# A change to a kernel

A Trainium2 kernel in raw Bass. Each change is traced through the code before it is run; then its result is given, and at the end why.

## The inputs

From the reference program:

~~~python
D_MODEL = 1024
BATCH = 1
SEQ = 256
DEPTH = 2
HEAD_DIM = 64
A_HEADS = 6
A_KV_HEADS = 2
A_GROUP = A_HEADS // A_KV_HEADS
A_WIDTH = A_HEADS * HEAD_DIM
CMP_BLOCK = 32
CMP_STRIDE = 16
SEL_BLOCK = 64
N_SELECT = 16
WINDOW = 512
NSA_Q_BLOCK = 64
FORCE = 1e4
B_HEADS = 4
B_WIDTH = B_HEADS * HEAD_DIM
CONV_K = 4
MLSTM_CHUNK = 64
C_HEADS = 6
C_NOPE = 64
C_ROPE = 32
C_V = 64
C_WIDTH = C_HEADS * C_V
Q_RANK = 192
KV_RANK = 128
ROPE_THETA = 10000.0
ATTN_Q_BLOCK = 128
D_MIX = A_WIDTH + B_WIDTH + C_WIDTH
REL_BUCKETS = 32
REL_MAX_DIST = 128
N_GROUPS = 4
EXPERTS_PER_GROUP = 8
N_EXPERTS = N_GROUPS * EXPERTS_PER_GROUP
TOP_K_INNER = 2
D_EXPERT = 256
EPS = 1e-6
NEG = -1e30
IN_SPLITS = (A_WIDTH, 3 * 2 * A_KV_HEADS * HEAD_DIM, 3 * A_HEADS,
             2 * B_WIDTH, B_WIDTH, 2 * B_HEADS, B_WIDTH,
             Q_RANK, KV_RANK, C_ROPE)
D_IN = 384 + 768 + 18 + 512 + 256 + 8 + 256 + 192 + 128 + 32
kernel_name = 'hybrid_nsa_mlstm_mla_hmoe'
~~~

The reference program's inputs, by name, type and shape:

~~~text
x: float32 [1, 256, 1024]
positions: int32 [1, 256]
rel_bias: float32 [32, 6]
norm1_g: float32 [2, 1024]
w_in: float32 [2, 1024, 2554]
nsa_cmp_pe: float32 [2, 2, 32, 64]
nsa_cmp_w1: float32 [2, 2, 32, 64, 64]
nsa_cmp_w2: float32 [2, 2, 64, 64]
nsa_q_norm: float32 [2, 64]
nsa_k_norm: float32 [2, 64]
nsa_out_norm: float32 [2, 384]
mlstm_conv: float32 [2, 4, 512]
mlstm_i_bias: float32 [2, 4]
mlstm_f_bias: float32 [2, 4]
mlstm_out_norm: float32 [2, 256]
mla_q_a_norm: float32 [2, 192]
mla_w_uq: float32 [2, 192, 576]
mla_kv_a_norm: float32 [2, 128]
mla_w_ukv: float32 [2, 128, 768]
mla_qk_norm: float32 [2, 2, 96]
mla_out_norm: float32 [2, 384]
w_out: float32 [2, 1024, 1024]
norm2_g: float32 [2, 1024]
moe_w_group: float32 [2, 1024, 4]
moe_b_group: float32 [2, 4]
moe_w_expert: float32 [2, 1024, 32]
moe_b_expert: float32 [2, 32]
moe_w_gate: float32 [2, 32, 1024, 256]
moe_w_up: float32 [2, 32, 1024, 256]
moe_w_down: float32 [2, 32, 256, 1024]
~~~

## The kernel

This version passes the check below. Parts that the changes do not touch are left out, as marked.

~~~python
from contextlib import ExitStack
import concourse.bass as bass
from concourse import mybir
ALU = mybir.AluOpType
ACT = mybir.ActivationFunctionType
AX = mybir.AxisListType
F32 = mybir.dt.float32
I32 = mybir.dt.int32
U32 = mybir.dt.uint32
P = 128
D = 1024
KM = D // P
SEQ = 256
CH = SEQ // P
DEPTH = 2
HD = 64
AH, AKV = 6, 2
AG = AH // AKV
AW = AH * HD
BH = 4
BW = BH * HD
CHD = 6
NOPE, ROPE = 64, 32
QK = NOPE + ROPE
QR, KVR = 192, 128
QRC = QR // 2
CMP_L, CMP_S = 32, 16
NCMP = (SEQ - CMP_L) // CMP_S + 1
CONV_K = 4
NG, EPG = 4, 8
NE = NG * EPG
FE = 256
NSLOT = 2 * SEQ
WIN = 128
EPS = 1e-6
NEG = -1e30
LOWEST = -3.0e38
BIASW = 384
C_KV, C_GATE, C_BQK, C_BV = AW, 1152, 1170, 1682
O_BV = C_BV - 512
O_IF, O_O, O_DQ = O_BV + BW, O_BV + BW + 8, O_BV + 2 * BW + 8
O_DKV, O_KR, PROJ = O_DQ + QR, O_DQ + QR + KVR, O_DQ + QR + KVR + ROPE
W_IN_ITEMS = [(0, 512), (512, 1170), (1170, 1682), (1682, 2194), (2194, 2554)]
SLOT = KM * 768
NSLOTS = 3
N_ITEMS = len(W_IN_ITEMS) + 2 + NE
E0 = N_ITEMS - NE
ITEM_DMAS = [1, 1, 3, 1, 1, 1, 1] + [3] * NE
C128 = [("ident", 128), ("flip", 128), ("before", 128), ("causal", 256), ("after", 256), ("iota", 512),
        ("inv_freq", 16), ("row_ok", 1), ("head_block", 6)]
C128_AT = {}
# ... lines 52 to 56 left out
BANK_USES = (
# ... lines 58 to 68 left out
N_GROUPS_ATT = 9
def group_uses():
    uses = []
    for s in range(N_GROUPS_ATT + 2):
        if s < N_GROUPS_ATT:
            uses += [(f"LA{s}", 2 * (s % 2)), (f"LB{s}", 2 * (s % 2) + 1)]
        if 1 <= s <= N_GROUPS_ATT:
            uses += [(f"PA{s - 1}", 4), (f"PB{s - 1}", 5)]
        if s >= 2:
            uses += [(f"O{s - 2}", 6 + s % 2)]
    return uses
# ... lines 80 to 84 left out
PER_BANK = [sum(b == k for _, b in BANK_USES) for k in range(8)]
USE = {}
# ... lines 87 to 89 left out
def landed_at(item):
    s = item % NSLOTS
    return s, 16 * sum(ITEM_DMAS[j] for j in range(s, item + 1, NSLOTS))
LANDED_PER_LAYER = [16 * sum(ITEM_DMAS[s::NSLOTS]) for s in range(NSLOTS)]
def trunk(nc, t, out):
    x_in, positions, rel_bias = t["x"], t["positions"], t["rel_bias"]
    ctx = ExitStack()
    with ctx:
        def sb(name, shape, dt=F32):
            return ctx.enter_context(nc.sbuf_tensor(name, shape, dt))
        waits_passed = ctx.enter_context(nc.semaphore("waits_passed"))
        def settle(eng):
            eng.sem_inc(waits_passed, 1)
        class Signal:
            def __init__(self, name, per, credit=0):
                self.sem = ctx.enter_context(nc.semaphore(name))
                self.per, self.credit = per, credit
            def at(self, lay, k):
                return lay * self.per + (k + self.credit)
# ... lines 109 to 111 left out
        ident = cst[:, 0:128]
        def const(name):
            a, w = C128_AT[name]
            return cst[:, a:a + w]
        ones = sb("ones", [P, P])
# ... lines 117 to 143 left out
        arena = sb("arena", [P, 24200])
        at = [0]
        def carve(*shape, parts=P, start=None):
            n = 1
            for s in shape:
                n *= s
            a = at[0] if start is None else start
            if start is None:
                at[0] = a + n
            v = arena[0:parts, a:a + n]
            if len(shape) == 1:
                return v
            names = "abcde"[:len(shape)]
            kw = {names[i]: shape[i] for i in range(len(shape))}
            return v.rearrange(f"p ({' '.join(names)}) -> p {' '.join(names)}", **kw)
# ... lines 159 to 163 left out
        LP = [carve(768, start=xT_at), carve(768, start=xT_at + 768)]
# ... lines 165 to 188 left out
        PT = [carve(6, P, start=pt_at), carve(6, P, start=pt_at + 768)]
# ... lines 190 to 204 left out
        at[0] = moe_at
        xs = carve(KM, NSLOT + WIN)
        ysT = carve(KM, NSLOT + WIN)
        ys = carve(4, D, start=moe_at)
        S = carve(CH, NSLOT)
        tmpS = carve(NSLOT)
        Cw = carve(CH, NSLOT)
        tmpC = carve(NSLOT)
        cwT = carve(4, SEQ)
        xw = [carve(KM, WIN) for _ in range(3)]
        sg = carve(FE)
        h = carve(FE)
        hT = carve(2, WIN)
        rl = carve(CH, NG + NE)
        pg = carve(CH, 8)
# ... lines 220 to 225 left out
        base = carve(CH, NE)
        cnt = carve(NE)
        offs = carve(NE)
        junk = carve(NE)
        assert max(at[0], arena_att) <= 24200, (at[0], arena_att)
        i8g = sb("i8g", [P, CH, 8], U32)
        i8e = sb("i8e", [P, CH, 8], U32)
        offs_i = sb("offs_i", [1, NE], I32)
        pos_i = sb("pos_i", [P, CH], I32)
        PS = ctx.enter_context(nc.psum_tensor("PS", [P, 8, 512], F32))
        bias_rows = nc.dram_tensor("bias_rows", [AH, 512], F32, kind="Internal").ap()
        filled = [Signal(f"bank{b}_filled", PER_BANK[b]) for b in range(8)]
        evacuated = [Signal(f"bank{b}_evacuated", PER_BANK[b], credit=1) for b in range(8)]
        landed = [ctx.enter_context(nc.semaphore(f"slot{s}_landed")) for s in range(NSLOTS)]
        n_att_dmas, n_moe_dmas = 19, 5
        att_params = ctx.enter_context(nc.semaphore("att_params"))
        moe_params = ctx.enter_context(nc.semaphore("moe_params"))
        setup_dma = ctx.enter_context(nc.semaphore("setup_dma"))
        bias_dma = ctx.enter_context(nc.semaphore("bias_dma"))
        setup_mem = ctx.enter_context(nc.semaphore("setup_mem"))
        pe_setup = ctx.enter_context(nc.semaphore("pe_setup"))
        vec_setup = ctx.enter_context(nc.semaphore("vec_setup"))
        angles_ready = ctx.enter_context(nc.semaphore("angles_ready"))
        act_setup = ctx.enter_context(nc.semaphore("act_setup"))
        vec_step = ctx.enter_context(nc.semaphore("vec_step"))
        act_step = ctx.enter_context(nc.semaphore("act_step"))
        pool_step = ctx.enter_context(nc.semaphore("pool_step"))
        out_dma = ctx.enter_context(nc.semaphore("out_dma"))
# ... lines 254 to 300 left out
        S_ready = Signal("S_ready", 1)
        cw_ready = Signal("cw_ready", 1)
        xs_pad = Signal("xs_pad", 1)
        xw_ready = Signal("xw_ready", NE)
        gu_done = Signal("gu_done", NE, credit=3)
        sg_ready = Signal("sg_ready", NE)
        h_ready = Signal("h_ready", NE, credit=1)
        hT_full = Signal("hT_full", NE)
        hT_ready = Signal("hT_ready", NE, credit=1)
        y_full = Signal("y_full", NE, credit=NE)
        y_stored = Signal("y_stored", NE, credit=1)
        credited = [s for s in [*evacuated, gu_done, h_ready, hT_ready, y_full, y_stored]]
        def is_filled(lay, use):
            b, k = USE[use]
            return filled[b].sem, filled[b].at(lay, k)
        def is_evacuated(lay, use):
            b, k = USE[use]
            return evacuated[b].sem, evacuated[b].at(lay, k)
        def is_free(lay, use):
            b, k = USE[use]
            return evacuated[b].sem, evacuated[b].at(lay, k - 1)
        def bank(use):
            return PS[:, USE[use][0], :]
        def has_landed(lay, item, extra=0):
            s, v = landed_at(item)
            return landed[s], lay * LANDED_PER_LAYER[s] + v + extra
        def w_in_view(item):
            a, b = W_IN_ITEMS[item]
            return ring[:, item % NSLOTS, 0:KM * (b - a)].rearrange("p (m n) -> p m n", m=KM)
        w_cmp1 = ring[:, 2, KM * 512:KM * 512 + 2 * 16 * HD].rearrange("p (s j f) -> p s j f", s=2, j=16)
        def w_out_view(half):
            return ring[:, (5 + half) % NSLOTS, 0:KM * 512].rearrange("p (m n) -> p m n", m=KM)
        def w_gu(s):
            return ring[:, s, 0:KM * 2 * FE].rearrange("p (g m f) -> p g m f", g=2, m=KM)
        def w_dn(s):
            return ring[:, s, KM * 2 * FE:SLOT].rearrange("p (f d) -> p f d", f=2)
        SETUP_LOADS = 6
        PHASE_SETUP = 16 * SETUP_LOADS
        block = ctx.enter_context(nc.Block())
        @block.sync
        def _(sp):
            sp.dma_start(x[:, :, :], x_in.rearrange("b (c p) d -> p (b c) d", c=CH)).then_inc(setup_dma, 16)
            sp.dma_start(cst[:, :], t["c128"]).then_inc(setup_dma, 16)
            sp.dma_start(sel4[:, :], t["c4"]).then_inc(setup_dma, 16)
            sp.dma_start(arena[0:32, 0:AH], rel_bias).then_inc(setup_dma, 16)
            sp.dma_start(arena[0:33, 8:520], t["c33"]).then_inc(setup_dma, 16)
            sp.dma_start(pos_i[:, :], positions.rearrange("b (c p) -> p (b c)", c=CH),
                         allow_slow_non_contiguous=True).then_inc(setup_dma, 16)
            def load_expert(lay, e, s):
                q = lay * NE + e
                sp.dma_start(w_gu(s)[:, 0], t["moe_w_gate"].rearrange("l e (p m) f -> (l e) p m f", m=KM)[q])\
                    .then_inc(landed[s], 16)
                sp.dma_start(w_gu(s)[:, 1], t["moe_w_up"].rearrange("l e (p m) f -> (l e) p m f", m=KM)[q])\
                    .then_inc(landed[s], 16)
                sp.dma_start(w_dn(s), t["moe_w_down"].rearrange("l e (p m) d -> (l e) p m d", m=2)[q])\
                    .then_inc(landed[s], 16)
            with sp.Fori(0, DEPTH) as lay:
                used = [(y_full.sem, y_full.at(lay, -2)), (y_full.sem, y_full.at(lay, -1)),
                        (y_full.sem, y_full.at(lay, 0)),
                        is_filled(lay, "T0c1"), is_filled(lay, "T1b")]
                for i, (a, b) in enumerate(W_IN_ITEMS):
                    sp.wait_ge(*used[i])
                    src = t["w_in"].rearrange("l (p m) n -> l p m n", m=KM)[lay][:, :, a:b]
                    sp.dma_start(w_in_view(i), src).then_inc(landed[i % NSLOTS], 16)
                    if i == 2:
                        src = t["nsa_cmp_w1"].rearrange("l s (j b) d f -> l s (b d) j f", b=2)[lay]
                        for k in range(2):
                            sp.dma_start(w_cmp1[:, k], src[k]).then_inc(landed[2], 16)
                for half in range(2):
                    sp.wait_ge(*is_filled(lay, ["hid", "T3c1"][half]))
                    src = t["w_out"].rearrange("l (p m) n -> l p m n", m=KM)[lay][:, :, 512 * half:512 * half + 512]
                    sp.dma_start(w_out_view(half), src).then_inc(landed[(5 + half) % NSLOTS], 16)
                for e, use in enumerate(["T4c1", "wo10", "wo11"]):
                    sp.wait_ge(*is_filled(lay, use))
                    load_expert(lay, e, (E0 + e) % NSLOTS)
                with sp.Fori(0, 9) as it:
                    for u in range(3):
                        e = it * 3 + (3 + u)
                        sp.wait_ge(y_full.sem, y_full.at(lay, e - 2))
                        load_expert(lay, e, (E0 + 3 + u) % NSLOTS)
                for e in (30, 31):
                    sp.wait_ge(y_full.sem, y_full.at(lay, e - 2))
                    load_expert(lay, e, (E0 + e) % NSLOTS)
            sp.wait_ge(x_new.sem, x_new.at(DEPTH - 1, 1))
            sp.dma_start(out.rearrange("b (c p) d -> p (b c) d", c=CH), x[:, :, :]).then_inc(out_dma, 16)
            sp.wait_ge(out_dma, 16)
        @block.gpsimd
        def _(pool):
            for s in credited:
                pool.sem_inc(s.sem, s.credit)
            n = [0]
            def link(ins):
                n[0] += 1
                ins.then_inc(pool_step, 1)
                pool.wait_ge(pool_step, n[0])
            def att_load(l):
                def go(dst, src):
                    pool.dma_start(dst, src, allow_slow_non_contiguous=True).then_inc(att_params, 16)
                go(g1[:, :], t["norm1_g"].rearrange("l (p m) -> l p m", m=KM)[l])
                go(gq[:, :], t["nsa_q_norm"].unsqueeze(2)[l])
                go(gk[:, :], t["nsa_k_norm"].unsqueeze(2)[l])
                go(rows[0:16, :], t["mlstm_conv"].rearrange("l j (k c) -> l (j k) c", c=P)[l])
# ... lines 403 to 418 left out
            def moe_load(l):
                def go(dst, src):
                    pool.dma_start(dst, src, allow_slow_non_contiguous=True).then_inc(moe_params, 16)
                go(g2[:, :], t["norm2_g"].rearrange("l (p m) -> l p m", m=KM)[l])
                go(w_rout[:, :, 0:NG], t["moe_w_group"].rearrange("l (p m) n -> l p m n", m=KM)[l])
                go(w_rout[:, :, NG:], t["moe_w_expert"].rearrange("l (p m) n -> l p m n", m=KM)[l])
                go(b_rout[:, 0:NG], t["moe_b_group"].unsqueeze(1)[l].broadcast_to([P, NG]))
                go(b_rout[:, NG:], t["moe_b_expert"].unsqueeze(1)[l].broadcast_to([P, NE]))
# ... lines 427 to 438 left out
            with pool.Fori(0, DEPTH) as lay:
# ... lines 440 to 452 left out
                link(pool.memset(xs[:, :, NSLOT:], 0.0))
                pool.memset(ysT[:, :, NSLOT:], 0.0).then_inc(xs_pad.sem, 1)
                pool.wait_ge(w_ready.sem, w_ready.at(lay, 1))
                settle(pool)
                for c in range(CH):
                    link(pool.tensor_scalar(tmpC, const("iota"), st[:, 128 + 2 * c:129 + 2 * c],
                                            st[:, 132 + 2 * c:133 + 2 * c], ALU.is_equal, ALU.mult))
                    link(pool.tensor_scalar(Cw[:, c, :], const("iota"), st[:, 129 + 2 * c:130 + 2 * c],
                                            st[:, 133 + 2 * c:134 + 2 * c], ALU.is_equal, ALU.mult))
# ... lines 462 to 471 left out
        def _(pe):
# ... lines 473 to 482 left out
            with pe.Fori(0, DEPTH) as lay:
                def free(use):
                    pe.wait_ge(*is_free(lay, use))
                def fill(ins, use):
                    ins.then_inc(filled[USE[use][0]].sem, 1)
                def turn_tokens(prefix):
                    for i in range(4):
                        use = f"{prefix}{i}"
                        free(use)
                        for k in range(2):
                            for c in range(CH):
                                a = k * SEQ + c * P
                                m = pe.transpose(bank(use)[:, a:a + P], xn[:, c, 2 * i + k, :], ident)
                        fill(m, use)
# ... lines 497 to 500 left out
                def project(use, item, a, b, c, at0=0):
                    w = w_in_view(item)
                    o = W_IN_ITEMS[item][0]
                    for m in range(KM):
                        ins = pe.matmul(bank(use)[:, at0:at0 + b - a], xT[:, m, c * P:(c + 1) * P],
                                        w[:, m, a - o:b - o], start=(m == 0), stop=(m == KM - 1))
                    return ins
# ... lines 508 to 689 left out
                def operands(g, k):
                    hh = 2 * (g % 3) + k
                    if g < 6:
                        b = g // 3
                        return qT[:, hh, :], kT[:, b, hh // AG, :]
                    return mqT[:, hh, :], mkT[:, hh, :]
                def values(g, k, c):
                    hh = 2 * (g % 3) + k
                    if g < 6:
                        a = C_KV + (g // 3 + 1) * 256 + 128 + (hh // AG) * HD
                        return proj[:, c, a:a + HD]
                    return vC[:, c, hh, :]
# ... lines 702 to 717 left out
                def turn_weights(g):
                    pe.wait_ge(p_exp.sem, p_exp.at(lay, g + 1))
                    free(f"PA{g}")
                    for i in range(4):
                        m = pe.transpose(bank(f"PA{g}")[:, i * P:(i + 1) * P],
                                         LP[g % 2][:, 256 + i * P:256 + (i + 1) * P], ident)
                    fill(m, f"PA{g}")
                    free(f"PB{g}")
                    for i in range(2):
                        m = pe.transpose(bank(f"PB{g}")[:, i * P:(i + 1) * P], LP[g % 2][:, i * P:(i + 1) * P], ident)
                    fill(m, f"PB{g}")
                def weighted(g):
                    pe.wait_ge(*is_evacuated(lay, f"PA{g}"))
                    pe.wait_ge(*is_evacuated(lay, f"PB{g}"))
                    free(f"O{g}")
                    for c in range(CH):
                        for k in range(2):
                            o = bank(f"O{g}")[:, (c * 2 + k) * HD:(c * 2 + k + 1) * HD]
                            for s in range(c + 1):
                                i = 4 + k if c == 0 else 2 * k + s
                                m = pe.matmul(o, PT[g % 2][:, i, :], values(g, k, s), start=(s == 0), stop=(s == c))
                    fill(m, f"O{g}")
# ... lines 740 to 779 left out
                o = bank("rank")
                pe.matmul(o[:, 0:NE], const("before"), ind[:, 0, :], start=True, stop=True)
                pe.matmul(o[:, NE:2 * NE], ones[:, :], ind[:, 0, :], start=True, stop=False)
                pe.matmul(o[:, NE:2 * NE], const("before"), ind[:, 1, :], start=False, stop=True)
                pe.matmul(o[:, 2 * NE:3 * NE], ones[:, :], ind[:, 0, :], start=True, stop=False)
                fill(pe.matmul(o[:, 2 * NE:3 * NE], ones[:, :], ind[:, 1, :], start=False, stop=True), "rank")
                pe.wait_ge(S_ready.sem, S_ready.at(lay, 1))
                for mm in range(KM):
                    free(f"xs{mm}")
                    for c in range(CH):
                        m = pe.matmul(bank(f"xs{mm}"), xn[:, c, mm, :], S[:, c, :], start=(c == 0), stop=(c == 1))
                    fill(m, f"xs{mm}")
                for mm in range(KM):
                    pe.wait_ge(*is_evacuated(lay, f"xs{mm}"))
                def gate_up(e, u, ms):
                    s = (E0 + u) % NSLOTS
                    for m in ms:
                        ins = pe.matmul(PS[:, u % 3, :], xw[u % 3][:, m, :], w_gu(s)[:, :, m, :],
                                        start=(m == 0), stop=(m == KM - 1))
                    return ins
                def turn_h(e):
                    pe.wait_ge(h_ready.sem, h_ready.at(lay, e + 1))
                    pe.wait_ge(hT_ready.sem, hT_ready.at(lay, e))
                    for f in range(2):
                        m = pe.transpose(PS[:, 3, f * P:(f + 1) * P], h[:, f:FE:2], ident)
                    m.then_inc(hT_full.sem, 1)
                def down(e, u):
                    s = (E0 + u) % NSLOTS
                    pe.wait_ge(hT_ready.sem, hT_ready.at(lay, e + 1))
                    pe.wait_ge(y_stored.sem, y_stored.at(lay, e))
                    for mm in range(KM):
                        for f in range(2):
                            m = pe.matmul(PS[:, 4 + mm // 4, (mm % 4) * WIN:(mm % 4 + 1) * WIN],
                                          w_dn(s)[:, f, mm * P:(mm + 1) * P], hT[:, f, :],
                                          start=(f == 0), stop=(f == 1))
                    m.then_inc(y_full.sem, 1)
                def start(e, u, extra):
                    pe.wait_ge(xw_ready.sem, xw_ready.at(lay, e + 1))
                    pe.wait_ge(*has_landed(lay, E0 + u, extra))
                start(0, 0, 0)
                gate_up(0, 0, range(KM)).then_inc(gu_done.sem, 1)
                def step(e, u, extra):
                    start(e, u, extra)
                    gate_up(e, u, range(KM // 2))
                    turn_h(e - 1)
                    gate_up(e, u, range(KM // 2, KM)).then_inc(gu_done.sem, 1)
                    down(e - 1, u + 2)
                with pe.Fori(0, 10) as it:
                    for u in range(3):
                        step(it * 3 + (1 + u), 1 + u, it * 48)
                step(31, 1, 480)
                turn_h(31)
                down(31, 1)
                pe.wait_ge(cw_ready.sem, cw_ready.at(lay, 1))
                for i in range(2):
                    free(f"cw{i}")
                    for k in range(2):
                        for c in range(CH):
                            s = 2 * i + k
                            m = pe.transpose(bank(f"cw{i}")[:, k * SEQ + c * P:k * SEQ + (c + 1) * P],
                                             Cw[:, c, s * P:(s + 1) * P], ident)
                    fill(m, f"cw{i}")
                pe.wait_ge(y_stored.sem, y_stored.at(lay, NE))
                for i in range(8):
                    s, k = i // 2, i % 2
                    free(f"ys{i}")
                    for j in range(4):
                        m = pe.transpose(bank(f"ys{i}")[:, j * P:(j + 1) * P],
                                         ysT[:, 4 * k + j, s * P:(s + 1) * P], ident)
                    fill(m, f"ys{i}")
                for i in range(2):
# ... lines 851 to 862 left out
        def _(act):
# ... lines 864 to 868 left out
            with act.Fori(0, DEPTH) as lay:
                def evac(dst, src, use, last=True, **kw):
                    ins = act.activation(dst, src, ACT.Copy, **kw)
                    if last:
                        ins.then_inc(evacuated[USE[use][0]].sem, 1)
                def full(use):
                    act.wait_ge(*is_filled(lay, use))
                def square_sums(dst, src, to):
                    return act.activation(dst, src, ACT.Square, accum_out=to)
                steps = [0]
                def step(ins):
                    steps[0] += 1
                    ins.then_inc(act_step, 1)
                    act.wait_ge(act_step, steps[0])
                def root(v, width, sig=None):
                    step(act.activation(v, v, ACT.Ln, bias=eps_col[0:v.shape[0], :], scale=1.0 / width))
                    ins = act.activation(v, v, ACT.Exp, scale=-0.5)
                    if sig is not None:
                        ins.then_inc(sig.sem, 1)
# ... lines 888 to 1026 left out
                act.activation(st[:, 140:142], st[:, 138:140], ACT.Exp).then_inc(e2_exp.sem, 1)
                for mm in range(0, KM, 2):
                    full(f"xs{mm}")
                    evac(xs[:, mm, 0:NSLOT], bank(f"xs{mm}"), f"xs{mm}", scale=g2[:, mm:mm + 1])
                for mm in range(KM):
                    act.wait_ge(*is_evacuated(lay, f"xs{mm}"))
                act.wait_ge(xs_pad.sem, xs_pad.at(lay, 1))
                act.wait_ge(offs_ready.sem, offs_ready.at(lay, 1))
                def window(e, u):
                    settle(act)
                    o = act.value_load(offs_i[0:1, bass.ds(e, 1)], min_val=0, max_val=NSLOT)
                    act.wait_ge(gu_done.sem, gu_done.at(lay, e - 2))
                    act.activation(xw[u % 3], xs[:, :, bass.ds(o, WIN)], ACT.Copy).then_inc(xw_ready.sem, 1)
                def silu(e, u):
                    act.wait_ge(gu_done.sem, gu_done.at(lay, e + 1))
                    act.wait_ge(h_ready.sem, h_ready.at(lay, e))
                    act.activation(sg, PS[:, u % 3, 0:FE], ACT.Silu).then_inc(sg_ready.sem, 1)
                    act.wait_ge(hT_full.sem, hT_full.at(lay, e + 1))
                    act.wait_ge(y_full.sem, y_full.at(lay, e))
                    act.activation(hT[:, :, :], PS[:, 3, 0:2 * P].rearrange("p (f n) -> p f n", f=2), ACT.Copy)\
                        .then_inc(hT_ready.sem, 1)
                window(0, 0)
                window(1, 1)
                with act.Fori(0, 10) as it:
                    for u in range(3):
                        silu(it * 3 + u, u)
                        window(it * 3 + (u + 2), u + 2)
                silu(30, 0)
                silu(31, 1)
                full("cw0")
                evac(cwT[:, 0:2, :], bank("cw0").rearrange("p (k n) -> p k n", k=2), "cw0")
                for i in range(0, 8, 2):
# ... lines 1059 to 1061 left out
        def _(dve):
            n = [0]
            def link(ins):
                n[0] += 1
                ins.then_inc(vec_step, 1)
                dve.wait_ge(vec_step, n[0])
            dve.wait_ge(pe_setup, 1)
            dve.wait_ge(setup_dma, PHASE_SETUP)
            dve.tensor_copy(arena[0:AH, 520:1032], PS[0:AH, 0, :]).then_inc(vec_setup, 1)
            TWO_PI = 6.283185307179586
            C1 = 6.28125
            C2 = 0.0019350051879882812
            C3 = TWO_PI - C1 - C2
            MAGIC = 12582912.0
# ... lines 1076 to 1079 left out
            link(dve.tensor_scalar(kk, ang, 1.0 / TWO_PI, MAGIC, ALU.mult, ALU.add))
            link(dve.tensor_scalar(kk, kk, MAGIC, None, ALU.subtract))
            for cc in (C1, C2, C3):
                link(dve.scalar_tensor_tensor(ang, kk, -cc, ang, ALU.mult, ALU.add))
            link(dve.tensor_scalar(ang, ang, 3.1415925, -3.1415925, ALU.min, ALU.max))
            link(dve.tensor_scalar(kk, ang, 0.5, None, ALU.mult))
            dve.sem_inc(angles_ready, 1)
            dve.wait_ge(pe_setup, 2)
            dve.tensor_copy(bias_t[:, :, :], PS[:, 0:AH, 0:BIASW]).then_inc(vec_setup, 1)
            dve.wait_ge(act_setup, 2)
            cosf = cosn[:, :, :].rearrange("p c f -> p (c f)")
# ... lines 1091 to 1093 left out
            dve.sem_inc(x_new.sem, 1)
            def bc(ap, shape):
                return ap.unsqueeze(len(ap.shape)).broadcast_to(shape)
            with dve.Fori(0, DEPTH) as lay:
                dve.sem_clear(vec_step)
                n[0] = 0
                def full(use):
                    dve.wait_ge(*is_filled(lay, use))
                def release(ins, use):
                    ins.then_inc(evacuated[USE[use][0]].sem, 1)
                def normalise_tokens(sig):
                    dve.wait_ge(sig.sem, sig.at(lay, 1))
                    for c in range(CH):
                        dve.tensor_scalar(xn[:, c], x[:, c, :].rearrange("p (q m) -> p m q", m=KM), st[:, c:c + 1], None,
                                          ALU.mult).then_inc(xn_ready.sem, 1)
# ... lines 1109 to 1242 left out
                dve.wait_ge(*is_evacuated(lay, "clog"))
                dve.tensor_tensor(cl, cl, bc(cmx, [P, 2 * AH, NCMP]), ALU.subtract).then_inc(clog_pre.sem, 1)
                dve.wait_ge(f_log.sem, f_log.at(lay, 1))
                link(dve.scalar_tensor_tensor(rowf, rowf, 0.0, rowa, ALU.min, ALU.subtract))
# ... lines 1247 to 1262 left out
                for i in range(2):
                    full(f"mB{i}")
                    src = bank(f"mB{i}").rearrange("p (k n) -> p k n", k=2)
                    dve.tensor_tensor(E1[:, 2 * i:2 * i + 2, :], src,
                                      const("after").unsqueeze(1).broadcast_to([P, 2, SEQ]), ALU.add).then_inc(e_pre.sem, 1)
                for i in range(2):
                    src = bank(f"mB{i}").rearrange("p (k n) -> p k n", k=2)
# ... lines 1270 to 1507 left out
                ins = dve.tensor_tensor(base, bank("rank")[:, 0:2 * NE].rearrange("p (c e) -> p c e", c=CH),
                                        offs.unsqueeze(1).broadcast_to([P, CH, NE]), ALU.add)
                release(ins, "rank")
                dve.wait_ge(*is_evacuated(lay, "rank"))
                for c in range(CH):
                    for k in range(2):
                        link(dve.tensor_tensor_reduce(junk, oh[:, k, c], base[:, c], 1.0, 0.0, ALU.mult, ALU.add,
                                                      st[:, 128 + 2 * c + k:129 + 2 * c + k]))
                dve.sem_inc(w_ready.sem, 1)
                for c in range(CH):
                    link(dve.tensor_scalar(tmpS, iota, st[:, 128 + 2 * c:129 + 2 * c], None, ALU.is_equal))
                    link(dve.scalar_tensor_tensor(S[:, c, :], iota, st[:, 129 + 2 * c:130 + 2 * c], tmpS, ALU.is_equal,
                                                  ALU.add))
                dve.sem_inc(S_ready.sem, 1)
                for mm in range(1, KM, 2):
                    full(f"xs{mm}")
                    release(dve.tensor_scalar(xs[:, mm, 0:NSLOT], bank(f"xs{mm}"), g2[:, mm:mm + 1], None, ALU.mult),
                            f"xs{mm}")
                def gated(e, u):
                    dve.wait_ge(sg_ready.sem, sg_ready.at(lay, e + 1))
                    dve.tensor_tensor(h, sg, PS[:, u % 3, FE:2 * FE], ALU.mult).then_inc(h_ready.sem, 1)
                def store(e):
                    o = dve.value_load(offs_i[0:1, bass.ds(e, 1)], min_val=0, max_val=NSLOT)
                    dve.wait_ge(y_full.sem, y_full.at(lay, e + 1))
                    for i in range(2):
                        ins = dve.tensor_copy(ysT[:, 4 * i:4 * i + 4, bass.ds(o, WIN)],
                                              PS[:, 4 + i, :].rearrange("p (m n) -> p m n", m=4))
                    ins.then_inc(y_stored.sem, 1)
                dve.wait_ge(xs_pad.sem, xs_pad.at(lay, 1))
                gated(0, 0)
                with dve.Fori(0, 10) as it:
                    for u in range(3):
                        e = it * 3 + (1 + u)
                        gated(e, 1 + u)
                        store(it * 3 + u)
                gated(31, 1)
                store(30)
                store(31)
                full("cw1")
                release(dve.tensor_copy(cwT[:, 2:4, :], bank("cw1").rearrange("p (k n) -> p k n", k=2)), "cw1")
                for i in range(1, 8, 2):
# ... lines 1549 to 1556 left out
                dve.wait_ge(*is_evacuated(lay, "fo11"))
                dve.sem_inc(x_new.sem, 1)
_INS = ['x', 'positions', 'rel_bias', 'norm1_g', 'w_in', 'nsa_cmp_pe', 'nsa_cmp_w1', 'nsa_cmp_w2', 'nsa_q_norm',
        'nsa_k_norm', 'nsa_out_norm', 'mlstm_conv', 'mlstm_i_bias', 'mlstm_f_bias', 'mlstm_out_norm', 'mla_q_a_norm',
        'mla_w_uq', 'mla_kv_a_norm', 'mla_w_ukv', 'mla_qk_norm', 'mla_out_norm', 'w_out', 'norm2_g', 'moe_w_group',
        'moe_b_group', 'moe_w_expert', 'moe_b_expert', 'moe_w_gate', 'moe_w_up', 'moe_w_down']
def shape_constants():
    import numpy as np
# ... lines 1565 to 1589 left out
def kernel(**inputs):
# ... lines 1591 to 1598 left out
    for name, a in given.items():
        arrays[f"in_{name}"] = a
        aps[name] = nc.dram_tensor(f"in_{name}", a.shape, _mybir.dt.from_np(a.dtype), kind="ExternalInput").ap()
    out = nc.dram_tensor("out_0", (1, SEQ, D), F32, kind="ExternalOutput").ap()
# ... lines 1603 to 1606 left out
~~~

## The check

Each version is built for the chip and then run in the instruction-level simulator with its race detector on. The run must end, and the outputs must be finite and agree with the reference within bounds. A version can fail by a data race, a semaphore race, a deadlock, NaN or inf, wrong values, a read of memory that it has not written, or a refusal by the build. The simulator fills memory that was never written with NaN and refuses most reads of bytes that still belong to an earlier tile.

## Change 1, to the kernel above

~~~diff
--- before.py
+++ after.py
@@ -31,7 +31,9 @@
 NE = NG * EPG
 FE = 256
 NSLOT = 2 * SEQ
-WIN = 128
+WIN = 64
+NEX = NE - 1
+NJOB = 8
 EPS = 1e-6
 NEG = -1e30
 LOWEST = -3.0e38
@@ -43,9 +45,10 @@
 W_IN_ITEMS = [(0, 512), (512, 1170), (1170, 1682), (1682, 2194), (2194, 2554)]
 SLOT = KM * 768
 NSLOTS = 3
-N_ITEMS = len(W_IN_ITEMS) + 2 + NE
-E0 = N_ITEMS - NE
-ITEM_DMAS = [1, 1, 3, 1, 1, 1, 1] + [3] * NE
+E0 = len(W_IN_ITEMS) + 2
+ITEM_DMAS = [1, 1, 3, 1, 1, 1, 1] + [3] * NEX
+JOB_SLOT = (E0 + NEX) % NSLOTS
+JOB = NEX % 3
 C128 = [("ident", 128), ("flip", 128), ("before", 128), ("causal", 256), ("after", 256), ("iota", 512),
         ("inv_freq", 16), ("row_ok", 1), ("head_block", 6)]
 C128_AT = {}
@@ -212,8 +215,8 @@
         tmpC = carve(NSLOT)
         cwT = carve(4, SEQ)
         xw = [carve(KM, WIN) for _ in range(3)]
-        sg = carve(FE)
-        h = carve(FE)
+        sg = carve(FE // 2)
+        h = carve(FE // 2)
         hT = carve(2, WIN)
         rl = carve(CH, NG + NE)
         pg = carve(CH, 8)
@@ -227,10 +230,18 @@
         cnt = carve(NE)
         offs = carve(NE)
         junk = carve(NE)
+        jx = carve(NE)
+        jlast = carve(NE)
+        jfirst = carve(NE)
+        jM = carve(NJOB, NE)
+        jt = carve(NJOB, NE)
+        jobs = carve(2 * NJOB + 2)
         assert max(at[0], arena_att) <= 24200, (at[0], arena_att)
         i8g = sb("i8g", [P, CH, 8], U32)
         i8e = sb("i8e", [P, CH, 8], U32)
         offs_i = sb("offs_i", [1, NE], I32)
+        jobs_i = sb("jobs_i", [1, 2 * NJOB + 2], I32)
+        jobs_before = sb("jobs_before", [1, 1])
         pos_i = sb("pos_i", [P, CH], I32)
         PS = ctx.enter_context(nc.psum_tensor("PS", [P, 8, 512], F32))
         bias_rows = nc.dram_tensor("bias_rows", [AH, 512], F32, kind="Internal").ap()
@@ -301,15 +312,21 @@
         S_ready = Signal("S_ready", 1)
         cw_ready = Signal("cw_ready", 1)
         xs_pad = Signal("xs_pad", 1)
-        xw_ready = Signal("xw_ready", NE)
-        gu_done = Signal("gu_done", NE, credit=3)
-        sg_ready = Signal("sg_ready", NE)
-        h_ready = Signal("h_ready", NE, credit=1)
-        hT_full = Signal("hT_full", NE)
-        hT_ready = Signal("hT_ready", NE, credit=1)
-        y_full = Signal("y_full", NE, credit=NE)
-        y_stored = Signal("y_stored", NE, credit=1)
-        credited = [s for s in [*evacuated, gu_done, h_ready, hT_ready, y_full, y_stored]]
+        xw_ready = Signal("xw_ready", NEX)
+        gu_done = Signal("gu_done", NEX, credit=3)
+        sg_ready = Signal("sg_ready", NEX)
+        h_ready = Signal("h_ready", NEX, credit=1)
+        hT_full = Signal("hT_full", NEX)
+        hT_ready = Signal("hT_ready", NEX, credit=1)
+        y_full = Signal("y_full", NEX, credit=2)
+        y_stored = Signal("y_stored", NEX, credit=3)
+        jobs_made = Signal("jobs_made", 1)
+        slot_left = Signal("slot_left", 1, credit=1)
+        job = {n: Signal(f"job_{n}", 0, credit=c) for n, c in
+               (("gu_landed", 0), ("dn_landed", 0), ("xw_ready", 0), ("gu_done", 1), ("sg_ready", 0), ("h_ready", 1),
+                ("hT_full", 0), ("hT_ready", 0), ("y_full", 1), ("y_stored", 1))}
+        credited = [*evacuated, gu_done, h_ready, hT_ready, y_full, y_stored, slot_left, job["gu_done"], job["h_ready"],
+                    job["y_full"], job["y_stored"]]
         def is_filled(lay, use):
             b, k = USE[use]
             return filled[b].sem, filled[b].at(lay, k)
@@ -324,6 +341,13 @@
         def has_landed(lay, item, extra=0):
             s, v = landed_at(item)
             return landed[s], lay * LANDED_PER_LAYER[s] + v + extra
+        def job_counts(eng):
+            return (eng.value_load(jobs_i[0:1, 2 * NJOB:2 * NJOB + 1], min_val=1, max_val=NJOB),
+                    eng.value_load(jobs_i[0:1, 2 * NJOB + 1:2 * NJOB + 2], min_val=0, max_val=NJOB * DEPTH))
+        def job_entry(eng, column, it, most):
+            return eng.value_load(jobs_i[0:1, bass.ds(it + column * NJOB, 1)], min_val=0, max_val=most)
+        def wait_job(eng, name, g, unit=1):
+            eng.wait_ge(job[name].sem, g * unit + job[name].credit)
         def w_in_view(item):
             a, b = W_IN_ITEMS[item]
             return ring[:, item % NSLOTS, 0:KM * (b - a)].rearrange("p (m n) -> p m n", m=KM)
@@ -352,11 +376,11 @@
                     .then_inc(landed[s], 16)
                 sp.dma_start(w_gu(s)[:, 1], t["moe_w_up"].rearrange("l e (p m) f -> (l e) p m f", m=KM)[q])\
                     .then_inc(landed[s], 16)
-                sp.dma_start(w_dn(s), t["moe_w_down"].rearrange("l e (p m) d -> (l e) p m d", m=2)[q])\
+                sp.dma_start(w_dn(s), t["moe_w_down"].rearrange("l e (m p) d -> (l e) p m d", m=2)[q])\
                     .then_inc(landed[s], 16)
             with sp.Fori(0, DEPTH) as lay:
-                used = [(y_full.sem, y_full.at(lay, -2)), (y_full.sem, y_full.at(lay, -1)),
-                        (y_full.sem, y_full.at(lay, 0)),
+                used = [(y_full.sem, y_full.at(lay, -1)), (y_full.sem, y_full.at(lay, 0)),
+                        (slot_left.sem, slot_left.at(lay, 0)),
                         is_filled(lay, "T0c1"), is_filled(lay, "T1b")]
                 for i, (a, b) in enumerate(W_IN_ITEMS):
                     sp.wait_ge(*used[i])
@@ -378,9 +402,22 @@
                         e = it * 3 + (3 + u)
                         sp.wait_ge(y_full.sem, y_full.at(lay, e - 2))
                         load_expert(lay, e, (E0 + 3 + u) % NSLOTS)
-                for e in (30, 31):
-                    sp.wait_ge(y_full.sem, y_full.at(lay, e - 2))
-                    load_expert(lay, e, (E0 + e) % NSLOTS)
+                sp.wait_ge(y_full.sem, y_full.at(lay, NEX - 3))
+                load_expert(lay, NEX - 1, (E0 + NEX - 1) % NSLOTS)
+                sp.wait_ge(jobs_made.sem, jobs_made.at(lay, 1))
+                settle(sp)
+                sp.wait_ge(y_full.sem, y_full.at(lay, NEX - 2))
+                settle(sp)
+                n_jobs, before = job_counts(sp)
+                with sp.Fori(0, n_jobs) as it:
+                    q = lay * NE + job_entry(sp, 1, it, NE - 1)
+                    wait_job(sp, "gu_done", before + it)
+                    for k, name in enumerate(("moe_w_gate", "moe_w_up")):
+                        sp.dma_start(w_gu(JOB_SLOT)[:, k], t[name].rearrange("l e (p m) f -> (l e) p m f", m=KM)[q])\
+                            .then_inc(job["gu_landed"].sem, 16)
+                    wait_job(sp, "y_full", before + it)
+                    sp.dma_start(w_dn(JOB_SLOT), t["moe_w_down"].rearrange("l e (m p) d -> (l e) p m d", m=2)[q])\
+                        .then_inc(job["dn_landed"].sem, 16)
             sp.wait_ge(x_new.sem, x_new.at(DEPTH - 1, 1))
             sp.dma_start(out.rearrange("b (c p) d -> p (b c) d", c=CH), x[:, :, :]).then_inc(out_dma, 16)
             sp.wait_ge(out_dma, 16)
@@ -791,45 +828,60 @@
                     fill(m, f"xs{mm}")
                 for mm in range(KM):
                     pe.wait_ge(*is_evacuated(lay, f"xs{mm}"))
-                def gate_up(e, u, ms):
-                    s = (E0 + u) % NSLOTS
+                def gate_up(u, s, ms):
                     for m in ms:
-                        ins = pe.matmul(PS[:, u % 3, :], xw[u % 3][:, m, :], w_gu(s)[:, :, m, :],
-                                        start=(m == 0), stop=(m == KM - 1))
+                        for k in range(2):
+                            ins = pe.matmul(PS[k * WIN:(k + 1) * WIN, u % 3, 0:FE], xw[u % 3][:, m, :],
+                                            w_gu(s)[:, :, m, k * P:(k + 1) * P], start=(m == 0), stop=(m == KM - 1))
                     return ins
-                def turn_h(e):
-                    pe.wait_ge(h_ready.sem, h_ready.at(lay, e + 1))
-                    pe.wait_ge(hT_ready.sem, hT_ready.at(lay, e))
-                    for f in range(2):
-                        m = pe.transpose(PS[:, 3, f * P:(f + 1) * P], h[:, f:FE:2], ident)
-                    m.then_inc(hT_full.sem, 1)
-                def down(e, u):
-                    s = (E0 + u) % NSLOTS
-                    pe.wait_ge(hT_ready.sem, hT_ready.at(lay, e + 1))
-                    pe.wait_ge(y_stored.sem, y_stored.at(lay, e))
+                def turn_h():
+                    return pe.transpose(PS[:, 3, 0:P], h, ident)
+                def down(u, s):
                     for mm in range(KM):
                         for f in range(2):
-                            m = pe.matmul(PS[:, 4 + mm // 4, (mm % 4) * WIN:(mm % 4 + 1) * WIN],
-                                          w_dn(s)[:, f, mm * P:(mm + 1) * P], hT[:, f, :],
-                                          start=(f == 0), stop=(f == 1))
-                    m.then_inc(y_full.sem, 1)
+                            ins = pe.matmul(PS[:, 4 + u % 3, mm * WIN:(mm + 1) * WIN], w_dn(s)[:, f, mm * P:(mm + 1) * P],
+                                            hT[:, f, :], start=(f == 0), stop=(f == 1))
+                    return ins
                 def start(e, u, extra):
                     pe.wait_ge(xw_ready.sem, xw_ready.at(lay, e + 1))
                     pe.wait_ge(*has_landed(lay, E0 + u, extra))
+                def finish_turn(e):
+                    pe.wait_ge(h_ready.sem, h_ready.at(lay, e + 1))
+                    pe.wait_ge(hT_ready.sem, hT_ready.at(lay, e))
+                    turn_h().then_inc(hT_full.sem, 1)
+                def finish_down(e, u):
+                    pe.wait_ge(hT_ready.sem, hT_ready.at(lay, e + 1))
+                    pe.wait_ge(y_stored.sem, y_stored.at(lay, e - 2))
+                    down(u, (E0 + u) % NSLOTS).then_inc(y_full.sem, 1)
                 start(0, 0, 0)
-                gate_up(0, 0, range(KM)).then_inc(gu_done.sem, 1)
-                def step(e, u, extra):
-                    start(e, u, extra)
-                    gate_up(e, u, range(KM // 2))
-                    turn_h(e - 1)
-                    gate_up(e, u, range(KM // 2, KM)).then_inc(gu_done.sem, 1)
-                    down(e - 1, u + 2)
-                with pe.Fori(0, 10) as it:
+                gate_up(0, E0 % NSLOTS, range(KM)).then_inc(gu_done.sem, 1)
+                with pe.Fori(0, NEX // 3) as it:
                     for u in range(3):
-                        step(it * 3 + (1 + u), 1 + u, it * 48)
-                step(31, 1, 480)
-                turn_h(31)
-                down(31, 1)
+                        e = it * 3 + (1 + u)
+                        s = (E0 + 1 + u) % NSLOTS
+                        start(e, 1 + u, it * 48)
+                        gate_up(1 + u, s, range(KM // 2))
+                        finish_turn(it * 3 + u)
+                        gate_up(1 + u, s, range(KM // 2, KM)).then_inc(gu_done.sem, 1)
+                        finish_down(it * 3 + u, u)
+                finish_turn(NEX - 1)
+                finish_down(NEX - 1, (NEX - 1) % 3)
+                pe.wait_ge(jobs_made.sem, jobs_made.at(lay, 1))
+                pe.wait_ge(y_stored.sem, y_stored.at(lay, NEX - 2))
+                pe.wait_ge(hT_ready.sem, hT_ready.at(lay, NEX))
+                settle(pe)
+                n_jobs, before = job_counts(pe)
+                with pe.Fori(0, n_jobs) as it:
+                    g = before + it
+                    wait_job(pe, "xw_ready", g + 1)
+                    wait_job(pe, "gu_landed", g + 1, 32)
+                    gate_up(JOB, JOB_SLOT, range(KM)).then_inc(job["gu_done"].sem, 1)
+                    wait_job(pe, "h_ready", g + 1)
+                    turn_h().then_inc(job["hT_full"].sem, 1)
+                    wait_job(pe, "hT_ready", g + 1)
+                    wait_job(pe, "dn_landed", g + 1, 16)
+                    wait_job(pe, "y_stored", g)
+                    down(JOB, JOB_SLOT).then_inc(job["y_full"].sem, 1)
                 pe.wait_ge(cw_ready.sem, cw_ready.at(lay, 1))
                 for i in range(2):
                     free(f"cw{i}")
@@ -839,7 +891,9 @@
                             m = pe.transpose(bank(f"cw{i}")[:, k * SEQ + c * P:k * SEQ + (c + 1) * P],
                                              Cw[:, c, s * P:(s + 1) * P], ident)
                     fill(m, f"cw{i}")
-                pe.wait_ge(y_stored.sem, y_stored.at(lay, NE))
+                pe.wait_ge(y_stored.sem, y_stored.at(lay, NEX))
+                wait_job(pe, "y_stored", before + n_jobs)
+                pe.sem_inc(slot_left.sem, 1)
                 for i in range(8):
                     s, k = i // 2, i % 2
                     free(f"ys{i}")
@@ -1032,27 +1086,48 @@
                     act.wait_ge(*is_evacuated(lay, f"xs{mm}"))
                 act.wait_ge(xs_pad.sem, xs_pad.at(lay, 1))
                 act.wait_ge(offs_ready.sem, offs_ready.at(lay, 1))
+                def silu(u):
+                    return act.activation(sg, PS[:, u % 3, 0:P], ACT.Silu)
+                def copy_hT():
+                    return act.activation(hT[:, :, :], PS[:, 3, 0:P].rearrange("p (f n) -> p f n", f=2), ACT.Copy)
                 def window(e, u):
                     settle(act)
                     o = act.value_load(offs_i[0:1, bass.ds(e, 1)], min_val=0, max_val=NSLOT)
                     act.wait_ge(gu_done.sem, gu_done.at(lay, e - 2))
                     act.activation(xw[u % 3], xs[:, :, bass.ds(o, WIN)], ACT.Copy).then_inc(xw_ready.sem, 1)
-                def silu(e, u):
+                def gate(e, u):
                     act.wait_ge(gu_done.sem, gu_done.at(lay, e + 1))
                     act.wait_ge(h_ready.sem, h_ready.at(lay, e))
-                    act.activation(sg, PS[:, u % 3, 0:FE], ACT.Silu).then_inc(sg_ready.sem, 1)
+                    silu(u).then_inc(sg_ready.sem, 1)
                     act.wait_ge(hT_full.sem, hT_full.at(lay, e + 1))
                     act.wait_ge(y_full.sem, y_full.at(lay, e))
-                    act.activation(hT[:, :, :], PS[:, 3, 0:2 * P].rearrange("p (f n) -> p f n", f=2), ACT.Copy)\
-                        .then_inc(hT_ready.sem, 1)
+                    copy_hT().then_inc(hT_ready.sem, 1)
                 window(0, 0)
                 window(1, 1)
-                with act.Fori(0, 10) as it:
+                with act.Fori(0, NEX // 3 - 1) as it:
                     for u in range(3):
-                        silu(it * 3 + u, u)
+                        gate(it * 3 + u, u)
                         window(it * 3 + (u + 2), u + 2)
-                silu(30, 0)
-                silu(31, 1)
+                for e in range(NEX - 4, NEX):
+                    gate(e, e)
+                    if e + 2 < NEX:
+                        window(e + 2, e + 2)
+                act.wait_ge(jobs_made.sem, jobs_made.at(lay, 1))
+                act.wait_ge(h_ready.sem, h_ready.at(lay, NEX))
+                act.wait_ge(y_full.sem, y_full.at(lay, NEX))
+                settle(act)
+                n_jobs, before = job_counts(act)
+                with act.Fori(0, n_jobs) as it:
+                    g = before + it
+                    o = job_entry(act, 0, it, NSLOT)
+                    wait_job(act, "gu_done", g)
+                    act.activation(xw[JOB], xs[:, :, bass.ds(o, WIN)], ACT.Copy).then_inc(job["xw_ready"].sem, 1)
+                    wait_job(act, "gu_done", g + 1)
+                    wait_job(act, "h_ready", g)
+                    silu(JOB).then_inc(job["sg_ready"].sem, 1)
+                    wait_job(act, "hT_full", g + 1)
+                    wait_job(act, "y_full", g)
+                    copy_hT().then_inc(job["hT_ready"].sem, 1)
                 full("cw0")
                 evac(cwT[:, 0:2, :], bank("cw0").rearrange("p (k n) -> p k n", k=2), "cw0")
                 for i in range(0, 8, 2):
@@ -1065,6 +1140,7 @@
                 n[0] += 1
                 ins.then_inc(vec_step, 1)
                 dve.wait_ge(vec_step, n[0])
+            dve.memset(jobs_before[:, :], 0.0)
             dve.wait_ge(pe_setup, 1)
             dve.wait_ge(setup_dma, PHASE_SETUP)
             dve.tensor_copy(arena[0:AH, 520:1032], PS[0:AH, 0, :]).then_inc(vec_setup, 1)
@@ -1523,26 +1599,60 @@
                     full(f"xs{mm}")
                     release(dve.tensor_scalar(xs[:, mm, 0:NSLOT], bank(f"xs{mm}"), g2[:, mm:mm + 1], None, ALU.mult),
                             f"xs{mm}")
+                link(dve.tensor_scalar(jx, cnt, float(WIN), None, ALU.is_gt))
+                for k in range(2, SEQ // WIN):
+                    link(dve.scalar_tensor_tensor(jx, cnt, float(k * WIN), jx, ALU.is_gt, ALU.add))
+                link(dve.tensor_tensor_scan(jlast, ones[:, 0:NE], jx, 1.0, ALU.mult, ALU.add))
+                link(dve.tensor_tensor(jfirst, jlast, jx, ALU.subtract))
+                place = bc(iota[:, 0:NJOB], [P, NJOB, NE])
+                def by_expert(v):
+                    return v.unsqueeze(1).broadcast_to([P, NJOB, NE])
+                link(dve.tensor_tensor(jM, place, by_expert(jfirst), ALU.is_ge))
+                link(dve.tensor_tensor(jt, place, by_expert(jlast), ALU.is_lt))
+                link(dve.tensor_tensor(jM, jM, jt, ALU.mult))
+                link(dve.tensor_tensor(jt, place, by_expert(jfirst), ALU.subtract))
+                link(dve.tensor_scalar(jt, jt, 1.0, float(WIN), ALU.add, ALU.mult))
+                link(dve.tensor_scalar(jx, cnt, float(WIN), None, ALU.subtract))
+                link(dve.tensor_tensor(jt, jt, by_expert(jx), ALU.min))
+                link(dve.tensor_tensor(jt, jt, by_expert(offs), ALU.add))
+                link(dve.tensor_tensor(jt, jt, jM, ALU.mult))
+                link(dve.tensor_reduce(jobs[:, 0:NJOB], jt, AX.X, ALU.add))
+                link(dve.tensor_tensor(jt, jM, by_expert(iota[:, 0:NE]), ALU.mult))
+                link(dve.tensor_reduce(jobs[:, NJOB:2 * NJOB], jt, AX.X, ALU.add))
+                link(dve.tensor_copy(jobs[:, 0:1], offs[:, NE - 1:NE]))
+                link(dve.memset(jobs[:, NJOB:NJOB + 1], float(NE - 1)))
+                link(dve.tensor_copy(jobs[:, 2 * NJOB:2 * NJOB + 1], jlast[:, NE - 1:NE]))
+                link(dve.tensor_copy(jobs[0:1, 2 * NJOB + 1:], jobs_before[:, :]))
+                link(dve.tensor_tensor(jobs_before[:, :], jobs_before[:, :], jobs[0:1, 2 * NJOB:2 * NJOB + 1], ALU.add))
+                link(dve.tensor_copy(jobs_i[0:1, :], jobs[0:1, :]))
+                dve.sem_inc(jobs_made.sem, 1)
+                def gate_times_up(u):
+                    return dve.tensor_tensor(h, sg, PS[:, u % 3, P:2 * P], ALU.mult)
+                def store(o, u):
+                    return dve.tensor_copy(ysT[:, :, bass.ds(o, WIN)],
+                                           PS[:, 4 + u % 3, :].rearrange("p (m n) -> p m n", m=KM))
                 def gated(e, u):
                     dve.wait_ge(sg_ready.sem, sg_ready.at(lay, e + 1))
-                    dve.tensor_tensor(h, sg, PS[:, u % 3, FE:2 * FE], ALU.mult).then_inc(h_ready.sem, 1)
-                def store(e):
+                    gate_times_up(u).then_inc(h_ready.sem, 1)
+                def stored(e, u):
                     o = dve.value_load(offs_i[0:1, bass.ds(e, 1)], min_val=0, max_val=NSLOT)
                     dve.wait_ge(y_full.sem, y_full.at(lay, e + 1))
-                    for i in range(2):
-                        ins = dve.tensor_copy(ysT[:, 4 * i:4 * i + 4, bass.ds(o, WIN)],
-                                              PS[:, 4 + i, :].rearrange("p (m n) -> p m n", m=4))
-                    ins.then_inc(y_stored.sem, 1)
+                    store(o, u).then_inc(y_stored.sem, 1)
                 dve.wait_ge(xs_pad.sem, xs_pad.at(lay, 1))
                 gated(0, 0)
-                with dve.Fori(0, 10) as it:
+                with dve.Fori(0, NEX // 3) as it:
                     for u in range(3):
-                        e = it * 3 + (1 + u)
-                        gated(e, 1 + u)
-                        store(it * 3 + u)
-                gated(31, 1)
-                store(30)
-                store(31)
+                        gated(it * 3 + (1 + u), 1 + u)
+                        stored(it * 3 + u, u)
+                stored(NEX - 1, NEX - 1)
+                n_jobs, before = job_counts(dve)
+                with dve.Fori(0, n_jobs) as it:
+                    g = before + it
+                    o = job_entry(dve, 0, it, NSLOT)
+                    wait_job(dve, "sg_ready", g + 1)
+                    gate_times_up(JOB).then_inc(job["h_ready"].sem, 1)
+                    wait_job(dve, "y_full", g + 1)
+                    store(o, JOB).then_inc(job["y_stored"].sem, 1)
                 full("cw1")
                 release(dve.tensor_copy(cwT[:, 2:4, :], bank("cw1").rearrange("p (k n) -> p k n", k=2)), "cw1")
                 for i in range(1, 8, 2):
~~~

### Trace

1. The hunks in order.
 - Constants: `WIN` 128→64, `NEX`=31, `NJOB`=8, `E0`=7, `JOB_SLOT`=38%3=2, `JOB`=31%3=1.
 - Arena: `sg`, `h` halve; `jx`, `jlast`, `jfirst`, `jM`, `jt`, `jobs` are new; `jobs_i`, `jobs_before` are separate tensors.
 - Signals: per-layer counts become 31, `y_full` credit 2, `y_stored` credit 3; new `jobs_made`, `slot_left` and the `job` family, with their credits; helpers `job_counts`, `job_entry`, `wait_job`.
 - SP: `w_down` layout becomes `(m p)`, slot waits change, a dynamic job loop loads ring slot 2.
 - PE: gate/up goes to two 64-partition halves of banks 0-2, the transpose to bank 3, down to banks 4-6, then a job loop.
 - ACT: `gate`/`window` and a job loop.
 - DVE: job table, `gated`/`stored`, job loop.

2. Space. Saved words per partition: `xs` 512, `ysT` 512, `xw` 1536, `sg`+`h` 256, `hT` 128, together 2944. Added: 3·32 + 2·256 + 18 = 626. The MoE part of the arena shrinks. `ys` (4096 words at `moe_at`) still lies inside `xs` (8·576=4608), and PE turns `ysT` only after every window was read and stored. The Pool waits before the pad memsets are left out.

3. Layout of one expert. `xw[u % 3][:, m, :]` is [128,64]; the moving operand `w_gu(s)[:, :, m, k*P:(k+1)*P]` has 2·128=256 columns. The output is partitions 0-63 or 64-127 of one bank, columns 0-255. Do the interleaved groups k=0 and k=1 clear each other? The Trainium skill (PSUM page) puts the zero region at the bank times the written quadrants: quadrants 0-1 against 2-3. They are independent.
 Gate is columns 0-127 and up 128-255, as `silu` and `gate_times_up` read. `h` rows are (k, token); its transpose is [f, (k, token)], and `copy_hT` splits it into `hT[:, k, token]`. Feature = k·128+p, which is what `"l e (m p) d"` gives `w_dn`. Down fills 8·64=512 columns, one bank. These agree.

4. Ring slots. Expert e sits in slot (7+e)%3. Expert 30 loads after `y_full.at(lay, 28)`, so expert 27 is finished, same slot 1. Jobs use slot 2, last held by expert 28; SP waits `y_full.at(lay, 29)`, that is experts 0-28. At the next layer slot 0 (expert 29) waits for 30 downs, slot 1 (expert 30) for 31, slot 2 for `slot_left` = lay+1, raised after every job is stored. The 38 items of `ITEM_DMAS` match; `it * 48` is three DMAs of 16 per trip.

5. Main pipeline. PE loop runs e=1..30 and finishes 0..29, then 30. ACT: gates 0..26 and windows 2..28 in 9 trips, then gates 27..30 with windows 29, 30. DVE: `gated` 0..30, `stored` 0..30.
 - Bank e%3: `window(e)` follows `gate(e-2)`, which waited for `gated(e-3)`. Free.
 - `xw[e%3]`: `gu_done.at(e-2)` means expert e-3 is multiplied.
 - `h`: `gate(e+1)` follows the wait for `hT_full(e+1)`, so transpose e is done before `gated(e+1)`.
 - `hT`: copy e waits for e downs. Bank 3: transpose e waits for copy e-1.
 - Bank 4+e%3: `y_stored.at(lay, e-2)` is e+1 in layer 0; with credit 3 it means e-2 stores, through expert e-3. First trips need 1, 2, 3, met by the credit.
 No cycle: `finish_turn(e)` needs `gated(e)`, which DVE places before `stored(e-1)`.

6. Do overlapping stores stay ordered? Windows are 64 wide and experts average 16 rows, so `stored(e)` overwrites the tail of `stored(e-1)` in `ysT`. The old wait made `down(e)` follow every earlier store. Now the `y_stored` wait behind `y_full(e+1)` reaches only `stored(e-3)`, and `y_full(e+1)` and `sg_ready(e+2)` prove DVE only through `gated(e)`, queued before `stored(e-1)`. No semaphore separates the two writes.
 Both run on DVE, with `gated(e+1)` between them, except before `stored(30)`. The skill (Vector engine page) calls the queue strict FIFO and says the next operation does not start until the pipe empties, but warns that this is no visibility fence for a read after a write. Here nothing on DVE reads `ysT`; it is write after write. The old `store` increments only on its second copy, so completion in queue order is relied on there. The values come out right; whether the detector demands a semaphore for this pair stays a residual risk.

7. Job table. `jx` is the sum of cnt>64, >128, >192; cnt is at most 256, one slot per token. The scan starts at 1: `jlast` = 1+running sum. Extra windows total at most 7, since sum of (cnt-1)/64 is below 8; with job 0 that is 8 = `NJOB`. Example cnt=150, first=1: jx=2, starts min(64,86)=64 and min(128,86)=86, covering 64..149. Extras stay inside their expert's rows. Job 0 is overwritten with `offs[31]` and 31; if that offset is 512, its window fills the 64-wide pad. Every one of the 512 slots is written, and a spill into expert e+1 ends before that expert's own first 64 rows do.

8. Table bytes. `jobs` columns 0-7, 8-15, 16 and 17 are all written before `tensor_copy(jobs_i...)`; `jobs_before` is zeroed at the start, then updated under `link`. Readers SP, PE and ACT wait for `jobs_made` and `settle`; DVE has its own linked waits. Layer 1 rewrites `jobs_i` after all jobs of layer 0, each of which needed every engine's read.

9. Job loop, g=0. ACT has waited for `h_ready` 31 and `y_full` 31, so bank 1 and `hT` are free. PE waits `y_stored.at(29)`: bank 5 (expert 28) is free; and `hT_ready` 31: bank 3 is free. ACT waits `gu_done` 1 (credit), copies `xw[1]`; PE waits 32 on `gu_landed`, multiplies, waits `h_ready` 2, transposes, waits `hT_ready` 1, `dn_landed` 16, `y_stored` 1. At g=1 SP reloads gate/up only after `gu_done` 2, and down after `y_full` 2. Bank 1 is rewritten after `h_ready` 2. Two DMAs share `gu_landed`, but the full 32 is awaited and no later load is in flight. The last job closes alike, and layer 1 begins at g=`before`.

10. Job 0 store against `stored(30)`: job `h_ready` follows `stored(30)` in DVE completion order and PE waits for it before down. Ordered. The same wait shows bank 6 (expert 29) is read before the `cw` transposes; their banks are left out.

11. Credits. Could `slot_left`'s PE increment meet layer 0's wait for 1? PE needs job `y_stored` credit, which Pool issues later than `slot_left`'s credit. Closed.

12. Legality. M=64 outputs start at partition 0 or 64; new DVE inputs start at partition 0; writes to PSUM are fp32. Dynamic bounds in `Fori` come from `value_load`; `lay`-based waits already use such expressions, though the builder's handling of a loaded bound is not visible.

13. Forecast. No fault is certain. The riskiest new access is `ysT[:, :, bass.ds(o, WIN)]` in `stored(e)` after `y_stored.at(lay, e - 2)`; DVE queue order, with `gated(e+1)` between except before `stored(30)`, is what carries it. If that is not accepted, the failure is a data race. A pass is the likelier result.

Verdict before the run: it passes the check (chance of passing: 66 in 100).

### Result

The version failed with a data race.

~~~text
RaceCondition: Single-core race (core 0)
WRITE(arena) without proper synchronization with prior op WRITE(arena) which is DVE instruction #370, but this WRITE is only synchronized with DVE instructions through #369.
Prior Instruction I-3466 : DVE TensorCopy out=[dt.float32@arena_set:R[DVE_tmp_3471][[24200, 128], [576, 8], [1, 64]]] in=[dt.float32@PS_set+2048:[[4096, 128], [1, 512]]]  update:S[y_stored]++1
Current Instruction I-3495 : DVE TensorCopy out=[dt.float32@arena_set:R[DVE_tmp_3500][[24200, 128], [576, 8], [1, 64]]] in=[dt.float32@PS_set+2560:[[4096, 128], [1, 512]]]  update:S[y_stored]++1
~~~

## Trying a fix

Step 6 found this: `stored(1)`, I-3495 reading bank 5, overwrites the `ysT` window of `stored(0)`, DVE #370 reading bank 4, while ordered only through #369. DVE must await preceding `y_stored` increments; job stores already follow the `h_ready` and `y_stored` waits in PE.

~~~diff
--- before.py
+++ after.py
@@ -1638,4 +1638,5 @@
                     o = dve.value_load(offs_i[0:1, bass.ds(e, 1)], min_val=0, max_val=NSLOT)
                     dve.wait_ge(y_full.sem, y_full.at(lay, e + 1))
+                    dve.wait_ge(y_stored.sem, y_stored.at(lay, e))
                     store(o, u).then_inc(y_stored.sem, 1)
                 dve.wait_ge(xs_pad.sem, xs_pad.at(lay, 1))
~~~

`y_stored.at(lay, e)` is 31·lay + e + 3: the credit, all earlier layers and exactly stores 0 to e-1. DVE has already issued all of those, so no cycle arises, and each later increment follows the counted ones. No space is added. The remaining risk is a hidden fault in the shifted arena, in the left-out bank uses or in the dynamic job loop, which the run had not reached. Chance of passing: 77 in 100.

The patched version passed the check.

The pass confirms that one DVE wait in `stored` removes the report. The job stores need no such wait, because the printed `h_ready` and `y_stored` waits in PE order them. The version was not run on a chip. The patch cures the fault: each store awaits all earlier ones. It gives up only overlap between successive stores on DVE. PE keeps three down banks and its `e - 2` wait. The wait need not stand on DVE, as the try has it: `finish_down` could wait for `y_stored.at(lay, e)` on PE, which also orders the stores. That would hold each down behind the store before it and so give up the use of the three down banks.

## Why change 1 failed

The rule comes from the message: the detector wants proven completion between overlapping writes on DVE. Before the change the credit was 1 and PE waited `y_stored.at(lay, e)`, so `down(e)`, and with it the next copy, followed every earlier store. The Trainium skill calls the queue strict FIFO (PSUM page) and warns that a read after a write on DVE is not safe without a wait (Vector engine page); neither settles this write after write, so harm on a chip is unsettled.

The trace in hindsight. Step 6 went wrong in its conclusion. It found the pair and wrote "No semaphore separates the two writes", then concluded "Here nothing on DVE reads `ysT`; it is write after write" and "The values come out right". The first of these is true, but it does not order the two writes; the second is not shown by a run that stopped at the race. FIFO order was given more weight than a checker that asks for proven completion allows. Step 6 also places the strict FIFO statement on the Vector engine page, while it stands on the PSUM page.

Its comparison with the old `store` also fails. There a later instruction's increment was awaited, which vouches for the copy issued before it. In the new loop the increment of `stored(e - 1)` is not awaited before `stored(e)`.

The printed code showed this: the credit rose from 1 to 3, PE's wait fell from `e` to `e - 2`, and the DVE code wraps dependent operations in `link`, which waits on its own semaphore. Step 6 then ranked the missing order as a residual risk, and step 13 called it the riskiest access and still forecast a pass. The counts in steps 4, 5, 7 and 9 hold on recount, and the patched version passes with them unchanged.

To carry over. When a change deepens buffering by raising a credit and loosening a wait, list every ordering the old wait also gave, overlapping writes by one engine at run-time offsets among them. For this race detector, of two overlapping writes on DVE the first must be proven complete before the second: a completion increment of the first write, or of a later compute instruction of its engine, is awaited directly or through a chain of waits on other engines, or an explicit drain stands between them. On DVE, queue order alone does not count.
